# A change to a kernel

A Trainium2 kernel in Tile. Each change is traced through the code before it is run; then its result is given, and at the end why.

## The inputs

From the reference program:

~~~python
D_MODEL = 1024
BATCH = 1
SEQ = 128
DEPTH = 1
DEC_BATCH = 1
DEC_SEQ = 512
PAST_LEN = 128
GRID_W = 64
D_S5 = D_MODEL
S5_GROUP = 16
N_S5_GROUPS = D_S5 // S5_GROUP
S5_STATE = 64
D_POOL = D_MODEL // 2
POOL_WINDOWS = (2, 4, 8, 16)
N_POOL_GROUPS = len(POOL_WINDOWS)
POOL_GROUP = D_POOL // N_POOL_GROUPS
D_IN = D_S5 + D_POOL + 2 * D_MODEL
D_FF = 4 * D_MODEL
N_MOD = 6
DEEPNORM_ALPHA = (2.0 * DEPTH) ** 0.25
DEEPNORM_BETA = (8.0 * DEPTH) ** -0.25
LN_EPS = 1e-6
kernel_name = 'hybrid_s5_pool_diffusion_step'
_first_inputs = setup_inputs
_narrow_inputs = setup_inputs
~~~

The reference program's inputs, by name, type and shape:

~~~text
x_prompt: float32 [1, 128, 1024]
x_sample: float32 [1, 512, 1024]
state_s5: float32 [1, 1, 2, 2, 64, 64]
c: float32 [1, 1024]
c_ctx: float32 [1024]
w_ada: float32 [1, 1024, 6144]
b_ada: float32 [1, 6144]
w_in: float32 [1, 1024, 3584]
b_in: float32 [1, 3584]
s5_lam_re: float32 [1, 2, 64, 64]
s5_lam_im: float32 [1, 2, 64, 64]
s5_log_dt: float32 [1, 2, 64]
s5_b_re: float32 [1, 2, 64, 64, 16]
s5_b_im: float32 [1, 2, 64, 64, 16]
s5_c_re: float32 [1, 2, 64, 16, 64]
s5_c_im: float32 [1, 2, 64, 16, 64]
s5_d: float32 [1, 2, 1024]
w_glu: float32 [1, 1024, 1024]
b_glu: float32 [1, 1024]
w_proj_a: float32 [1, 1024, 1024]
w_pool: float32 [1, 4, 128, 128]
pool_scale: float32 [1, 512]
w_proj_b: float32 [1, 512, 1024]
w_out: float32 [1, 1024, 1024]
b_out: float32 [1, 1024]
ln1_g: float32 [1, 1024]
ln1_b: float32 [1, 1024]
w_mlp1: float32 [1, 1024, 4096]
b_mlp1: float32 [1, 4096]
w_mlp2: float32 [1, 4096, 1024]
b_mlp2: float32 [1, 1024]
ln2_g: float32 [1, 1024]
ln2_b: float32 [1, 1024]
~~~

## The kernel

This version passes the check below. Parts that the changes do not touch are left out, as marked.

~~~python
import math
from contextlib import ExitStack
import numpy as np
import concourse.bass as bass
import concourse.tile as tile
from concourse import mybir
from concourse._compat import with_exitstack
F32 = mybir.dt.float32
F32R = mybir.dt.float32r
I32 = mybir.dt.int32
AF = mybir.ActivationFunctionType
ALU = mybir.AluOpType
AX = mybir.AxisListType
P = 128
D = 1024
NT = 640
NTT = 5
KT = 8
TC = 8
NC = NT // TC
CP = 16
G = 64
ZS = NC + 1
FF = 4 * D
ALPHA = 2.0 ** 0.25
EPS = 1e-6
SEG = ((0, 320), (320, 320))
SEG_MLP = ((0, 384), (384, 256))
C_BIN, C_BADA, C_BGLU, C_PSC, C_BM1, C_N = 0, 28, 76, 84, 88, 120
@with_exitstack
def hybrid_kernel(ctx: ExitStack, tc: tile.TileContext, xin, cc, w_ada0, w_ada, w_in, w_glu, w_pa, w_pool, w_pb,
                  w_out, w_m1, w_m2, cols, rows, brow, lam, bpk, cpk, ddg, s0, cst, invc, out, nstate):
    nc = tc.nc
    V, S, T = nc.vector, nc.scalar, nc.tensor
    dma = nc.sync.dma_start
    cnt = [0]
    def nm(s):
        cnt[0] += 1
        return f"{s}_{cnt[0]}"
    keep = ctx.enter_context(tc.tile_pool(name="keep", bufs=1))
    wp = ctx.enter_context(tc.tile_pool(name="wp", bufs=3))
    hp = ctx.enter_context(tc.tile_pool(name="hp", bufs=8))
    dp = ctx.enter_context(tc.tile_pool(name="dp", bufs=1, space=bass.MemoryType.DRAM))
    s5ctx = ctx.enter_context(ExitStack())
    s5p = s5ctx.enter_context(tc.tile_pool(name="s5p", bufs=1))
    genctx = ctx.enter_context(ExitStack())
    genp = genctx.enter_context(tc.tile_pool(name="gen", bufs=1, side="right"))
    pp = [s5ctx.enter_context(tc.tile_pool(name="pp", bufs=2, space=bass.MemoryType.PSUM))]
    axn = [4]
    def hslot(shape, dtype, name):
        return hp.tile(shape, dtype, tag="h", name=nm(name))
    prectx = s5ctx.enter_context(ExitStack())
    sub = [prectx.enter_context(tc.tile_pool(name="pre", bufs=1))]
    def sub_tile(tag, bufs, pool=None):
        return lambda shape, name: (pool or sub[0]).tile(shape, F32, tag=tag, bufs=bufs, name=nm(name))
    mat4, half = sub_tile("m4", 6), sub_tile("u2", 7)
    def bank2(name="ps"):
        return pp[0].tile([P, 2, 512], F32, tag="mm", name=nm(name))
    def bank(name="ax"):
        return pp[0].tile([P, 512], F32, tag="ax", bufs=axn[0], name=nm(name))
    ident = keep.tile([P, P], F32, name="ident")
    colt = keep.tile([P, C_N], F32, name="colt")
    modc = keep.tile([P, 4, KT, 2], F32, name="modc")
    epst = keep.tile([P, 1], F32, name="epst")
    sc = keep.tile([P, KT, 32], F32, name="sc")
    cct = keep.tile([P, KT, 2], F32, name="cct")
    dd = genp.tile([P, 2, 256], F32, name="dd")
# ... lines 68 to 71 left out
    pws = sub[0].tile([P, G, TC], F32, name="pws")
    pqs = genp.tile([P, G, TC], F32, name="pqs")
    pwt = sub[0].tile([P, 2, G, TC], F32, name="pwt")
    pqt = genp.tile([P, 2, G, TC], F32, name="pqt")
    lmr = s5p.tile([P, 2, G], F32, name="lmr")
    lmi = s5p.tile([P, 2, G], F32, name="lmi")
    bm = genp.tile([P, G * 32 + 16], F32, name="bm")
    big0 = keep.tile([P, (ZS + 1) * 2 * G], F32, tag="big", bufs=1, name="big0")
    lamt = big0[:, 9728:9728 + 3 * G].rearrange("p (a g) -> p a g", a=3)
    nc.gpsimd.memset(bm[:, G * 32:], 0.0)
    def s5_angles():
        def exp_to(o, x):
            t = s5t([P, G])
            n = s5t([P, G])
            V.tensor_scalar(t, x, 1.4426950408889634, 12582912.0, op0=ALU.mult, op1=ALU.add)
            V.tensor_scalar(n, t, -12582912.0, None, op0=ALU.add)
            V.tensor_scalar(n, n, 127.0, -126.0, op0=ALU.min, op1=ALU.max)
            f = s5t([P, G])
            V.scalar_tensor_tensor(f, n, -0.693359375, x, op0=ALU.mult, op1=ALU.add)
            V.scalar_tensor_tensor(f, n, 2.12194440e-4, f, op0=ALU.mult, op1=ALU.add)
            V.tensor_scalar(t, f, 1.0 / 5040.0, None, op0=ALU.mult)
            for c in (1.0 / 720, 1.0 / 120, 1.0 / 24, 1.0 / 6, 0.5, 1.0):
                V.scalar_tensor_tensor(t, t, c, f, op0=ALU.add, op1=ALU.mult)
            V.tensor_scalar(n, n, 127.0, None, op0=ALU.add)
            e = sub[0].tile([P, G], I32, tag="s5i", bufs=1, name=nm("s5i"))
            V.tensor_copy(e, n)
            V.tensor_single_scalar(e, e, 23, op=ALU.logical_shift_left)
            V.scalar_tensor_tensor(o, t, 1.0, e.bitcast(F32), op0=ALU.add, op1=ALU.mult)
        scr = big0[:, 0:20 * G].rearrange("p (a g) -> p a g", g=G)
        idx = [0]
        def s5t(shape):
            i = idx[0]
            idx[0] += 1
            return scr[:, i, :]
        lr, li, ldt = lamt[:, 0], lamt[:, 1], lamt[:, 2]
        dt = s5t([P, G])
        exp_to(dt, ldt)
        th = s5t([P, G])
        V.tensor_tensor(th, li, dt, op=ALU.mult)
        rdt = s5t([P, G])
        V.tensor_tensor(rdt, lr, dt, op=ALU.mult)
        mag = s5t([P, G])
        exp_to(mag, rdt)
        ang = half([P, 2, 2, G], "ang")
        kq, r = ang[:, 0], ang[:, 1]
        V.tensor_scalar(kq[:, 0], th, 1.0 / (2 * math.pi), 0.25, op0=ALU.mult, op1=ALU.add)
        V.tensor_scalar(kq[:, 1], th, 1.0 / (2 * math.pi), None, op0=ALU.mult)
        V.tensor_scalar(kq, kq, 12582912.0, None, op0=ALU.add)
        V.tensor_scalar(kq, kq, -12582912.0, None, op0=ALU.add)
        thb = th.unsqueeze(1).broadcast_to([P, 2, G])
        V.scalar_tensor_tensor(r, kq, -6.28125, thb, op0=ALU.mult, op1=ALU.add)
        V.scalar_tensor_tensor(r, kq, -1.93500518798828125e-3, r, op0=ALU.mult, op1=ALU.add)
        V.scalar_tensor_tensor(r, kq, -3.0199159819567e-7, r, op0=ALU.mult, op1=ALU.add)
        V.tensor_scalar(r[:, 0], r[:, 0], math.pi / 2, None, op0=ALU.add)
        V.tensor_scalar(r, r, 3.1415925, -3.1415925, op0=ALU.min, op1=ALU.max)
        S.activation(r, r, AF.Sin)
        return s5t, lr, li, mag, r
    def s5_params(s5t, lr, li, mag, r):
        pw, tmp = [big0[:, 1280 + 1152 * i:2432 + 1152 * i].rearrange("p (a g k) -> p a g k", a=2, k=9) for i in range(2)]
        def cmul(o, a, b, n):
            ab = [a[i].broadcast_to([P, G, n]) for i in range(2)]
            t0, t1 = tmp[:, 0, :, 0:n], tmp[:, 1, :, 0:n]
            V.tensor_tensor(t0, ab[0], b[0], op=ALU.mult)
            V.tensor_tensor(t1, ab[1], b[1], op=ALU.mult)
            V.tensor_tensor(o[0], t0, t1, op=ALU.subtract)
            V.tensor_tensor(t0, ab[0], b[1], op=ALU.mult)
            V.tensor_tensor(t1, ab[1], b[0], op=ALU.mult)
            V.tensor_tensor(o[1], t0, t1, op=ALU.add)
        nc.gpsimd.memset(pw[:, 0, :, 0:1], 1.0)
        nc.gpsimd.memset(pw[:, 1, :, 0:1], 0.0)
        V.tensor_tensor(pw[:, 0, :, 1], mag, r[:, 0], op=ALU.mult)
        V.tensor_tensor(pw[:, 1, :, 1], mag, r[:, 1], op=ALU.mult)
        def pwr(a, b):
            return [pw[:, i, :, a:b] for i in range(2)]
        cmul(pwr(2, 3), pwr(1, 2), pwr(1, 2), 1)
        cmul(pwr(3, 5), pwr(2, 3), pwr(1, 3), 2)
        cmul(pwr(5, 9), pwr(4, 5), pwr(1, 5), 4)
        for i in range(2):
            S.copy(lmr[:, i], pw[:, 0, :, 8])
        S.mul(lmi[:, 0], pw[:, 1, :, 8], -1.0)
        S.copy(lmi[:, 1], pw[:, 1, :, 8])
        S.copy(pqt[0:64], pw[0:64, :, :, 1:9])
        S.copy(pqt[64:128], pw[64:128, :, :, 8:0:-1])
        den, dn2, lm1 = s5t([P, G]), s5t([P, G]), s5t([P, G])
        V.tensor_tensor(den, lr, lr, op=ALU.mult)
        V.tensor_tensor(dn2, li, li, op=ALU.mult)
        V.tensor_tensor(den, den, dn2, op=ALU.add)
        V.reciprocal(den, den)
        V.tensor_scalar(lm1, pw[:, 0, :, 1], -1.0, None, op0=ALU.add)
        cf = half([P, 2, G, 1], "cf")
        a, b = s5t([P, G]), s5t([P, G])
        V.tensor_tensor(a, lm1, lr, op=ALU.mult)
        V.tensor_tensor(b, pw[:, 1, :, 1], li, op=ALU.mult)
        V.tensor_tensor(a, a, b, op=ALU.add)
        V.tensor_tensor(cf[:, 0, :, 0], a, den, op=ALU.mult)
        V.tensor_tensor(a, pw[:, 1, :, 1], lr, op=ALU.mult)
        V.tensor_tensor(b, lm1, li, op=ALU.mult)
        V.tensor_tensor(a, a, b, op=ALU.subtract)
        V.tensor_tensor(cf[:, 1, :, 0], a, den, op=ALU.mult)
        pc = mat4([P, 2, G, 8], "pc")
        cmul([pc[:, 0], pc[:, 1]], [cf[:, 0], cf[:, 1]], pwr(0, 8), 8)
        S.copy(pwt[0:64], pc[0:64])
        S.copy(pwt[64:128], pc[64:128, :, :, ::-1])
        V.tensor_tensor(pws, pwt[:, 0], pwt[:, 1], op=ALU.add)
        V.tensor_tensor(pqs, pqt[:, 0], pqt[:, 1], op=ALU.add)
    class Ada:
        def __init__(self, mod, tile_of):
            self.mod, self.tile_of, self.k, self.ps, self.ws = mod, tile_of, 0, None, []
        def load(self, n=1):
            for _ in range(n):
                k = self.k + len(self.ws)
                if k < KT:
                    w = self.tile_of()
                    nc.gpsimd.dma_start(w, w_ada[self.mod, :, k * D:(k + 1) * D])
                    self.ws.append(w)
        def step(self, n=1):
            for _ in range(n):
                if not self.ws:
                    self.load()
                k, w = self.k, self.ws.pop(0)
                self.k += 1
                if k == 0:
                    self.ps = bank("psa")
                for q in range(4):
                    T.matmul(self.ps[32 * q:32 * q + 32, 0:256], sc[:, k, :], w[:, q * 256:(q + 1) * 256],
                             start=(k == 0), stop=(k == KT - 1), skip_group_check=True)
        def rows(self, row):
            S.copy(row, self.ps[:, 0:256])
            return row
        def cols(self, row, idx, plus_one):
            self.rows(row)
            ps = bank("psc")
            for f in range(2):
                T.transpose(ps[:, f * P:(f + 1) * P], row[:, f * P:(f + 1) * P], ident)
            src = ps[:, 0:256].rearrange("p (f q r) -> p q f r", f=2, q=4)[:, :, :, 0:2]
            b = colt[:, C_BADA + self.mod * KT:C_BADA + (self.mod + 1) * KT]
            b = b.rearrange("p (q f) -> p q f", q=4).unsqueeze(3).broadcast_to([P, 4, 2, 2])
            o = modc[:, idx].rearrange("p (q f) r -> p q f r", q=4)
            for r in range(2):
                V.scalar_tensor_tensor(o[:, :, :, r], src[:, :, :, r], 1.0 if plus_one else 0.0, b[:, :, :, r],
                                       op0=ALU.add, op1=ALU.add)
    def ln_st():
        return keep.tile([P, 2, 6], F32, tag="bnst", bufs=3, name=nm("st"))
    def ln_stats(x, mv):
        st = ln_st()
        for n in range(2):
            V.bn_stats(st[:, n, :], x[:, n * 512:(n + 1) * 512])
        V.bn_aggr(mv, st)
    def ln_scale(mv, n, tag):
        rs = keep.tile([P, 2, n], F32, tag=tag, bufs=3, name=nm("rs"))
        S.activation(rs[:, 0, :], mv[:, :, 1], AF.Sqrt, bias=epst)
        V.reciprocal(rs[:, 0, :], rs[:, 0, :])
        V.scalar_tensor_tensor(rs[:, 1, :], mv[:, :, 0], -1.0, rs[:, 0, :], op0=ALU.mult, op1=ALU.mult)
        return rs
    wa_h = lambda: hslot([P, D], F32, "wa")
    def shift_scale_load(q):
        ws = []
        for k2 in range(4):
            n = 4 * q + k2
            w = big0[:, 3584 + (n - 8) * 1024:3584 + (n - 7) * 1024] if 8 <= n < 14 else \
                wa_h() if n < 8 else wp.tile([P, D], F32, tag="wr", bufs=2, name=nm("wa"))
            dma(w, w_ada0[q, k2])
            ws.append(w.rearrange("p (k g c) -> p k g c", k=2, g=4))
        return ws
    def shift_scale(q):
        ps = bank("psa")
        for k2 in range(4):
            for kk in range(2):
                for g in range(4):
                    T.matmul(ps[32 * g:32 * g + 32, 0:P], sc[:, 2 * k2 + kk, :], wss[q][k2][:, kk, g, :],
                             start=(k2 + kk == 0), stop=(k2 + kk == 4), skip_group_check=True)
        row = half([P, P], "row")
        S.copy(row, ps[:, 0:P])
        pc = bank("psc")
        T.transpose(pc[:, 0:P], row, ident)
        src = pc[:, 0:P].rearrange("p (m f r) -> p m f r", m=2, f=2)
        for mod in range(2):
            b = colt[:, C_BADA + mod * KT + 2 * q:C_BADA + mod * KT + 2 * q + 2].unsqueeze(2).broadcast_to([P, 2, 2])
            V.scalar_tensor_tensor(modc[:, mod, 2 * q:2 * q + 2, :], src[:, mod, :, 0:2], float(mod), b,
                                   op0=ALU.add, op1=ALU.add)
# ... lines 252 to 260 left out
    mv5 = keep.tile([P, NTT, 2], F32, name="mv5")
# ... lines 262 to 264 left out
        S.activation(xs[t], xs[t], AF.Identity, scale=rs[:, 0, :], bias=rs[:, 1, :])
    def split(raw, hi, lo):
        S.copy(hi, raw)
        V.tensor_tensor(lo, raw, hi.bitcast(F32), op=ALU.subtract)
    def wsplit(src, n=D, to=None):
        raw = wp.tile([P, D], F32, tag="wr", bufs=2, name=nm("wr"))
        hl = wp.tile([P, 2, D], F32R, tag="wh", name=nm("wh")) if to is None else to
        dma(raw[:, 0:n], src)
        split(raw[:, 0:n], hl[:, 0, 0:n], hl[:, 1, 0:n])
        return hl
    PASS = ((0, 0), (0, 1), (1, 0))
    def mm_k(ps, hl, xk, k, nk, segs):
        for i, (wh, xh) in enumerate(PASS):
            for n, (o, ln) in enumerate(segs):
                T.matmul(ps[:, n, 0:ln], hl[:, wh, k * P:(k + 1) * P], xk[:, xh, o:o + ln],
                         start=(k == 0 and i == 0), stop=(k == nk - 1 and i == 2))
    def mm(hl, xk, segs=SEG):
        ps = bank2()
        for k in range(len(xk)):
            mm_k(ps, hl, xk[k], k, len(xk), segs)
        return ps
    def v2(ps):
        return ps[:, :, 0:320]
    def tv(t):
        return t.rearrange("p (n c) -> p n c", n=2)
    ud = dp.tile([KT, TC, P, NC], F32, name="ud")
    urd = dp.tile([KT, TC, P, NC], F32, name="urd")
    yd = dp.tile([KT, TC, P // 8, 8 * NC], F32, name="yd")
    sd = dp.tile([KT, 32, 4, 480], F32, name="sd")
    qd = dp.tile([KT, P, 16 * P], F32, name="qd")
    mbd = dp.tile([KT, P, NT], F32, name="mbd")
    gad = dp.tile([KT, P, NT], F32, name="gad")
    gbd = dp.tile([KT, P, NT], F32, name="gbd")
    ubd = dp.tile([4, P, NT], F32, name="ubd")
    def ua_evac(m, ps):
        uj = half([P, TC, NC], "uj")
        S.activation(uj[:, ::-1, :].rearrange("p j (n c) -> p j n c", n=2),
                     v2(ps).rearrange("p n (c j) -> p j n c", j=TC),
                     AF.Identity, bias=colt[:, C_BIN + m:C_BIN + m + 1])
        dma(ud[m].rearrange("j p c -> p j c"), uj)
        ur = half([P, TC, NC], "ujr")
        nc.gpsimd.tensor_copy(ur[:, :, 0:CP], uj[:, :, CP - 1::-1])
        nc.gpsimd.tensor_copy(ur[:, :, CP:NC], uj[:, :, NC - 1:CP - 1:-1])
        dma(urd[m].rearrange("j p c -> p j c"), ur)
    order_w, ready_w = [*range(2, 12), *range(20, 28), *range(12, 20)], []
    def next_w():
        while order_w and len(ready_w) < 2:
            ready_w.append(wsplit(w_in[order_w.pop(0)]))
        return ready_w.pop(0)
    hx = []
    hl0, hl1 = wsplit(w_in[0]), wsplit(w_in[1])
# ... lines 316 to 318 left out
    for k in range(KT):
# ... lines 320 to 322 left out
        T.transpose(pb[:, 0:P], xs[0][:, k * P:(k + 1) * P], ident)
        hf = half([P, NT], "hf")
        S.activation(hf[:, P:NT], pa, AF.Identity, scale=modc[:, 1, k, 0:1], bias=modc[:, 0, k, 0:1])
        S.activation(hf[:, 0:P], pb[:, 0:P], AF.Identity, scale=modc[:, 1, k, 1:2], bias=modc[:, 0, k, 1:2])
        hk = hslot([P, 2, NT], F32R, "hk")
        V.tensor_copy(hk[:, 0, :], hf)
        V.tensor_tensor(hk[:, 1, :], hf, hk[:, 0, :].bitcast(F32), op=ALU.subtract)
        hx.append(hk)
        if k % 2:
            if k < KT - 1:
                shift_scale(k // 2 + 1)
            if k == 1:
                ang = s5_angles()
            if k == 5:
                s5_params(*ang)
            for hl, pu in ((hl0, pu0), (hl1, pu1)):
                for kk in (k - 1, k):
                    mm_k(pu, hl, hx[kk], kk, KT, SEG)
    ua_evac(0, pu0)
    ua_evac(1, pu1)
    dma(dd, ddg)
    V.tensor_tensor(dd[:, 0, :], dd[:, 0, :], dd[:, 1, :], op=ALU.add)
    zt = keep.tile([P, (ZS + 1) // 2, 2, G, 2], F32, tag="big", bufs=1, name="zt")
    def state(n):
        return zt[:, n // 2, :, :, n % 2]
    nc.gpsimd.memset(state(0), 0.0)
    s0t = s5p.tile([P, 2, G], F32, name="s0t")
    dma(s0t, s0)
    oyt, bt = sub_tile("oy", 1, genp), sub_tile("b3", 3)
    c3t, qgt, sqt = sub_tile("c3", 2, genp), sub_tile("q5", 1, genp), sub_tile("sq", 1, genp)
    def outer(o, tab, tsum, cf, g0, n, sign):
        sh = [P, n, TC, 16]
        tr, ti, ts = [t[:, g0:g0 + n, :].unsqueeze(3).broadcast_to(sh) for t in (tab[:, 0], tab[:, 1], tsum)]
        c0, c1, c2 = [c.unsqueeze(2).broadcast_to(sh) for c in cf]
        o0, o1 = [o[:, :, r, :].rearrange("p l (s i) -> p l s i", i=16) for r in range(2)]
        y = oyt([P, 8, TC, 16], "oy")[:, 0:n]
        V.tensor_tensor(y, ts, c0, op=ALU.mult)
        V.tensor_tensor(o0, ti, c1, op=ALU.mult)
        V.tensor_tensor(o1, tr, c2, op=ALU.mult)
        V.tensor_tensor(o0, y, o0, op=ALU.subtract)
        if sign > 0:
            V.tensor_tensor(o1, o1, y, op=ALU.add)
        else:
            V.tensor_tensor(o1, o1, y, op=ALU.subtract)
    bmv = bm[:, 0:G * 32].rearrange("p (g b i) -> p g b i", g=G, b=2)
    us = {}
    def load_u(m):
        us_ = []
        for d in (ud, urd):
            u = half([P, 8, NC], "u")
            dma(u, d[m].rearrange("j (i g) c -> (j i) g c", g=8))
            us_.append(u)
        return us_
    def gen_in(e):
        b = bt([P, 4, 3, 16], "b")
        dma(b[:, :, 0:2, :], bpk[:, e])
        nc.gpsimd.tensor_tensor(b[:, :, 2, :], b[:, :, 0, :], b[:, :, 1, :], op=ALU.add)
        nc.gpsimd.tensor_tensor(b[:, :, 1, :], b[:, :, 1, :], b[:, :, 0, :], op=ALU.subtract)
        wt = mat4([P, 4, 2, P], "wt")
        outer(wt, pwt, pws, [b[:, :, i, :] for i in (0, 2, 1)], 4 * e, 4, 1)
        S.copy(bmv[0:64, 4 * e:4 * e + 4, :, :], wt[0:64, :, :, 0:16])
        S.copy(bmv[64:128, 4 * e:4 * e + 4, :, :], wt[64:128, :, :, P - 16:P])
        w = mat4([P, 4, 2, P], "w")
        for h in range(2):
            ps = bank("pst")
            for i in range(4):
                T.transpose(ps[:, i * P:(i + 1) * P], wt[:, 2 * h + i // 2, i % 2, :], ident)
            S.copy(w[:, 2 * h:2 * h + 2].rearrange("p a b c -> p (a b c)"), ps)
        return w
    def in_proj(e, w):
        m = e // 2
        if m not in us:
            us[m] = load_u(m)
        for h in range(2):
            ps = bank("psz")
            for r in range(2):
                for l in range(2):
                    o = (r * 2 + l) * NC
                    for d in range(2):
                        T.matmul(ps[64 * d:64 * d + 64, o:o + NC], w[:, 2 * h + l, r, 64 * d:64 * d + 64],
                                 us[m][d][:, (e % 2) * 4 + 2 * h + l, :], start=True, stop=True, skip_group_check=True)
            g0 = 4 * e + 2 * h
            pv = ps[:, 0:4 * NC].rearrange("p (r l c a) -> p r l c a", r=2, l=2, a=2)
            for a in range(2):
                S.copy(zt[:, a:a + NC // 2, :, g0:g0 + 2, 1 - a].rearrange("p c r l -> p r l c"), pv[:, :, :, :, a])
    def scan_step(s):
        ta = s5p.tile([P, 2, 2, G], F32, tag="ta", bufs=2, name=nm("ta"))
        tb = s5p.tile([P, 2, 2, G], F32, tag="tb", bufs=2, name=nm("tb"))
        if 0 < s < CP:
            cur, nxt = [zt[:, n // 2:n // 2 + CP // 2 + 1:CP // 2, :, :, n % 2] for n in (s, s + 1)]
            lr_, li_ = [q.unsqueeze(1).broadcast_to([P, 2, 2, G]) for q in (lmr, lmi)]
            a, b, swp = ta, tb, cur[:, :, ::-1, :]
        else:
            cur, nxt = state(CP + s) if s else s0t, state(CP + 1 + s)
            lr_, li_ = lmr, lmi
            a, b, swp = ta[:, 0], tb[:, 0], cur[:, ::-1, :]
        V.tensor_tensor(a, lr_, cur, op=ALU.mult)
        V.tensor_tensor(b, li_, swp, op=ALU.mult)
        V.tensor_tensor(a, a, nxt, op=ALU.add)
        V.tensor_tensor(nxt, a, b, op=ALU.add)
    qs, outs, tms = {}, {}, {}
    def gen_q(m):
        c = c3t([P, 8, 3, 16], "c")
        dma(c[:, :, 0:2, :].rearrange("p (a l) r i -> p a l r i", a=2), cpk[:, 2 * m:2 * m + 2])
        nc.gpsimd.tensor_tensor(c[:, :, 2, :], c[:, :, 0, :], c[:, :, 1, :], op=ALU.add)
        q = qgt([P, 8, 2, 160], "q")
        for o in (0, 144):
            S.copy(q[:, :, 0, o:o + 16], c[:, :, 0, :])
            S.mul(q[:, :, 1, o:o + 16], c[:, :, 1, :], -1.0)
        nc.gpsimd.tensor_tensor(c[:, :, 1, :], c[:, :, 0, :], c[:, :, 1, :], op=ALU.subtract)
        outer(q[:, :, :, 16:144], pqt, pqs, [c[:, :, i, :] for i in (0, 2, 1)], 8 * m, 8, -1)
        dma(qd[m].rearrange("p (l r c) -> p l r c", l=8, r=2), q[:, :, :, 16:144])
        qs[m] = q
    def gen_t(m):
        ps2 = bank2("psq")
        pss = [ps2[:, 0], ps2[:, 1]]
        for gq in range(2):
            e, q = 2 * m + gq, qs[m][:, 4 * gq:4 * gq + 4]
            for r in range(2):
                c0 = 4 * e * 32 + r * 16
                for fb in range(2):
                    d = slice(64 * fb, 64 * fb + 64)
                    for l in range(4):
                        T.matmul(pss[fb][32 * l:32 * l + 32, gq * P:gq * P + P], bm[d, c0 + 32 * l:c0 + 32 * l + 32],
                                 q[d, l, r, 32 * fb:32 * fb + P],
                                 start=(r == 0 and gq == 0), stop=(r == 1), skip_group_check=True)
        sq = sqt([P, 2, 240], "sq")
        fw, bw = [ps[:, 0:256].rearrange("p (a b) -> p a b", a=2) for ps in pss]
        S.copy(sq[:, :, 0:112], bw[:, :, 0:112])
        S.copy(sq[:, :, 128:240], fw[:, :, 16:P])
        V.tensor_tensor(sq[:, :, 112:128], fw[:, :, 0:16],
                        dd[:, 0, 32 * m:32 * m + 32].rearrange("p (a b) -> p a b", a=2), op=ALU.add)
        V.tensor_tensor(sq[:, :, 112:128], sq[:, :, 112:128], bw[:, :, 112:P], op=ALU.add)
        dma(sd[m].rearrange("i l a -> l i a"), sq.rearrange("p a b -> p (a b)"))
    def load_out(e):
        m = e // 2
        if e % 2 == 0:
            tm = tmt([P, 4, 2, P], "tm")
            src = sd[m, 0:16].rearrange("i l (a b) -> i (l a) b", a=2)[:, :, 0:P]
            src = bass.AP(tensor=src.tensor, offset=src.offset, ap=[[16, TC]] + [list(d) for d in src.ap])
            dma(tm.rearrange("p l a f -> p (l a) f"), src)
            tms[m] = tm
        q = qt([P, 4, 2, P], "q")
        dma(q.rearrange("p l r c -> p (l r c)"), qd[m][:, (e % 2) * 1024:(e % 2) * 1024 + 1024])
        u = ut([P, 4, NC], "u")
        for hf, d in enumerate((ud, urd)):
            dma(u[64 * hf:64 * hf + 64], d[m, 4 * hf:4 * hf + 4].rearrange("j (i g) c -> (j i) g c", g=8)
                [:, (e % 2) * 4:(e % 2) * 4 + 4, :])
        outs[e] = q, u
    def out_proj(e):
        m, tm = e // 2, tms[e // 2]
        q, u = outs.pop(e)
        y = yt([P, 4, NC], "y")
        pss = [bank("psy"), bank("psy")]
        for l in range(4):
            for i in range(3):
                for hf in range(2):
                    d = slice(64 * hf, 64 * hf + 64)
                    o = pss[hf][:, l * NC:(l + 1) * NC]
                    if i < 2:
                        T.matmul(o, q[d, l, i, :], zt[d, 0:NC // 2, i, 4 * e + l, :], start=(i == 0), stop=False,
                                 skip_group_check=True)
                    else:
                        T.matmul(o, tm[d, l, e % 2, :], u[d, l, :], start=False, stop=True, skip_group_check=True)
        pf, pb = [ps[:, 0:4 * NC].rearrange("p (l c) -> p l c", l=4) for ps in pss]
        S.copy(y, pf)
        V.tensor_tensor(y[:, :, 0:CP], y[:, :, 0:CP], pb[:, :, CP - 1::-1], op=ALU.add)
        V.tensor_tensor(y[:, :, CP:NC], y[:, :, CP:NC], pb[:, :, NC - 1:CP - 1:-1], op=ALU.add)
        dma(yd[m].rearrange("j h f -> (j h) f")[:, (e % 2) * 4 * NC:(e % 2) * 4 * NC + 4 * NC],
            y.rearrange("p a b -> p (a b)"))
    def plain(m, func, dst):
        ps = mm(next_w(), hx)
        g = gt([P, NT], "g")
        S.activation(tv(g), v2(ps), func, bias=colt[:, C_BIN + m:C_BIN + m + 1])
        dma(dst, g)
    gt = half
    fillers = [(8 + i, AF.Identity, ubd[i]) for i in range(4)] + [(20 + i, AF.Sigmoid, gbd[i]) for i in range(8)] + \
              [(12 + i, AF.Sigmoid, gad[i]) for i in range(8)]
    def halves():
        while fillers:
            m, func, dst = fillers.pop(0)
            hl, ps = next_w(), bank2()
            for k in range(KT):
                mm_k(ps, hl, hx[k], k, KT, SEG)
                if k == 3:
                    yield
            g = gt([P, NT], "g")
            S.activation(tv(g), v2(ps), func, bias=colt[:, C_BIN + m:C_BIN + m + 1])
            dma(dst, g)
            yield
    def fill(n):
        for _ in range(n):
            if fillers:
                plain(*fillers.pop(0))
    wq = []
    def more_in(n, lead=0):
        for _ in range(n):
            if len(wq) < 16:
                wq.append(gen_in(len(wq)))
            if nin[0] < len(wq) - lead:
                in_proj(nin[0], wq[nin[0]])
                nin[0] += 1
    nin = [0]
    gen_q(0)
    for m in range(2, 8):
        ua_evac(m, mm(next_w(), hx))
        more_in(2, 1)
        if m in (4, 6):
            gen_t(m // 2 - 2)
            gen_q(m // 2 - 1)
    more_in(2)
    fill(1)
    gen_t(2)
    gen_q(3)
    more_in(3)
    prectx.close()
    sub[0] = s5ctx.enter_context(tc.tile_pool(name="post", bufs=1, reuse_waits="tile"))
    qt, tmt = sub_tile("q", 4), sub_tile("tm", 3)
    ut, yt, gt, yvt = sub_tile("uu", 4), sub_tile("y", 2), sub_tile("u2", 4), sub_tile("yv", 2)
    def segs_of(t):
        return t[:, 648:776], t[:, 0:640].rearrange("p (r c) -> p r c", c=80)[:, :, 8:72]
    def flat_of(t):
        return t[:, 0:P], t[:, P:NT].rearrange("p (r c) -> p r c", c=64)
    E = nc.gpsimd
    ybx, npp = [], [0]
    def pool_mix(gi):
        u = pool3([P, 784], "ub")
        if gi == 0:
            E.tensor_copy(u[:, 0:2 * G].rearrange("p (a g) -> p a g", a=2), state(NC - 1))
        E.memset(u, 0.0)
        for uv, dv in zip(segs_of(u), flat_of(ubd[gi])):
            nc.gpsimd.dma_start(uv, dv)
        ic = pool2([P, NT], "ic")
        nc.gpsimd.dma_start(ic, invc[gi:gi + 1, :].broadcast_to([P, NT]))
        yield
        s, lo, hi = u, 0, 784
        for lv in range(gi + 1):
            n = pool3([P, 784], "us")
            d0, d1 = ((1, 0), (1, 1), (2, 2), (4, 4))[lv]
            a, b_ = lo + d0, hi - d1
            E.tensor_tensor(n[:, a:b_], s[:, a - d0:b_ - d0], s[:, a + d1:b_ + d1], op=ALU.add)
            s, lo, hi = n, a, b_
        p = ic
        for sv, uv, iv in zip(segs_of(s), segs_of(u), flat_of(ic)):
            E.tensor_tensor(iv, sv, iv, op=ALU.mult)
            E.tensor_tensor(iv, iv, uv, op=ALU.subtract)
        pls.append(p)
        yield
    def pool_map(gi, p, wph):
        ph = hslot([P, 2, NT], F32R, "ph")
        split(p, ph[:, 0, :], ph[:, 1, :])
        ps = bank2()
        mm_k(ps, wph[:, :, gi * P:(gi + 1) * P], ph, 0, 1, SEG)
        f = gt([P, NT], "yb")
        S.activation(tv(f), v2(ps), AF.Identity, scale=colt[:, C_PSC + gi:C_PSC + gi + 1])
        yb = hslot([P, 2, NT], F32R, "ybx")
        split(f, yb[:, 0, :], yb[:, 1, :])
        ybx.append(yb)
    def pool_proj(m):
        gb = gt([P, NT], "gb")
        dma(gb, gbd[m])
        ps = mm(wsplit(w_pb[m], 512), ybx)
        V.tensor_tensor(tv(gb), v2(ps), tv(gb), op=ALU.mult)
        dma(mbd[m], gb)
    vx = []
    def gelu(m):
        y = gt([P, TC, NC], "yn")
        dma(y, yd[m].rearrange("j h (g c) -> (h g) j c", g=8))
        f = yvt([P, NT], "vf")
        S.activation(f.rearrange("p (c j) -> p c j", j=TC), y.rearrange("p j c -> p c j"), AF.Gelu_apprx_tanh)
        vh = hslot([P, 2, NT], F32R, "vx")
        split(f, vh[:, 0, :], vh[:, 1, :])
        vx.append(vh)
    for s in range(NC - CP - 1):
        scan_step(s)
        if s == CP - 1:
            last = s5p.tile([P, 2, 2, G], F32, tag="ta", bufs=2, name="last")[:, 0]
            S.copy(last, state(CP))
            dma(nstate, last)
            S.copy(state(CP), s0t)
        if s % 11 == 3 and s < 50:
            gen_t(3 + s // 11)
            if s < 40:
                gen_q(4 + s // 11)
        if s % 4 == 0 and s < 61:
            fill(1)
    genctx.close()
    mixctx = ctx.enter_context(ExitStack())
    mixp = mixctx.enter_context(tc.tile_pool(name="mix", bufs=1, side="right", reuse_waits="tile"))
    pool3, pool2 = sub_tile("u", 4, mixp), sub_tile("p", 4, mixp)
    for e in range(4):
        load_out(e)
    part = halves()
    wph = wsplit(w_pool, 512)
    pls, mixing = [], [pool_mix(gi) for gi in range(4)]
    next(mixing[0])
    for gi in range(4):
        if gi < 3:
            next(mixing[gi + 1])
        next(mixing[gi])
    for e in range(16):
        out_proj(e)
        if e + 4 < 16:
            load_out(e + 4)
        if e < 6:
            next(part)
        if 5 <= e < 9:
            pool_map(e - 5, pls[e - 5], wph)
        if e > 8:
            pool_proj(npp[0])
            npp[0] += 1
        if e % 2 and e > 4:
            gelu(e // 2 - 2)
    gelu(6)
    pool_proj(7)
    gelu(7)
    mixctx.close()
    s5ctx.close()
    xp = ctx.enter_context(tc.tile_pool(name="xp", bufs=2, reuse_waits="tile"))
    pp[0] = ctx.enter_context(tc.tile_pool(name="pq", bufs=3, space=bass.MemoryType.PSUM, reuse_waits="tile"))
    axn[0] = 2
    sub[0] = ctx.enter_context(tc.tile_pool(name="xq", bufs=1, reuse_waits="tile"))
    x4 = sub_tile("x4", 9)
    def w8(shape, dtype, name):
        return xp.tile(shape, dtype, tag="w8", name=nm(name))
    def w10(name, n=4 * 320):
        t = xp.tile([P, 8 * 320], F32R, tag="w10", bufs=3, name=nm(name))
        return t[:, 0:2 * n].rearrange("p (a c) -> p a c", a=2)
    def brow_tile(src, tile_of, name="brow"):
        t = tile_of([P, D], name)
        dma(t, src.broadcast_to([P, D]))
        return t
    def row_tile():
        return sub[0].tile([P, 256], F32, tag="row", bufs=1, name=nm("row"))
    grd = dp.tile([2, P, 256], F32, name="grd")
    def gates(ada, i):
        row, br = row_tile(), x4([P, 256], "br")
        dma(br, rows[ada.mod].rearrange("(q f) -> q f", q=4).unsqueeze(1).broadcast_to([4, 32, 256]))
        V.tensor_tensor(row, ada.ps[:, 0:256], br, op=ALU.add)
        dma(grd[i], row)
        gs = []
        for r in range(2):
            g = xp.tile([P, D], F32, tag="gate", bufs=2, name=nm("gate"))
            dma(g.rearrange("p (q f) -> p q f", q=4),
                grd[i].rearrange("(q r) f -> r q f", q=4)[r:r + 1].broadcast_to([P, 4, 256]))
            gs.append(g)
        return gs
    gx = keep.tile([P, KT, 2, NT], F32R, tag="big", bufs=1, name="gx")
# ... lines 671 to 674 left out
    def ahead(n):
        for _ in range(n):
            if loads:
                loads.pop(0).load()
# ... lines 679 to 685 left out
        ps = gps[m] if m < 2 else mm(wsplit(w_glu[m]), vx)
# ... lines 687 to 692 left out
        S.activation(tv(sgm), v2(ps), AF.Sigmoid, bias=colt[:, C_BGLU + m:C_BGLU + m + 1])
        vf = x4([P, NT], "vf")
        V.tensor_tensor(vf, vx[m][:, 0, :].bitcast(F32), vx[m][:, 1, :].bitcast(F32), op=ALU.add)
        V.tensor_tensor(vf, vf, sgm, op=ALU.mult)
# ... lines 697 to 700 left out
    x1s = []
# ... lines 702 to 706 left out
    for m in range(KT):
        ga = x4([P, NT], "ga")
        dma(ga, gad[m])
        gb = x4([P, NT], "gb")
        dma(gb, mbd[m])
        ps = mm(wsplit(w_pa[m]), [gx[:, k] for k in range(KT)])
        V.tensor_tensor(tv(ga), v2(ps), tv(ga), op=ALU.mult)
        V.tensor_tensor(ga, ga, gb, op=ALU.add)
        mk = hslot([P, 2, NT], F32R, "mx")
        split(ga, mk[:, 0, :], mk[:, 1, :])
        mx.append(mk)
        ada4.step(1)
        ada4.load(1)
        if m < NTT:
            tmp = x4([P, D], "tmp")
            V.tensor_tensor(tmp, bo, g2[0 if m else 1], op=ALU.mult)
            V.scalar_tensor_tensor(x1s[m], x1s[m], ALPHA, tmp, op0=ALU.mult, op1=ALU.add)
    ada4.cols(row_tile(), 3, True)
    def add_gated(x, g, ps, c0, c1):
        V.tensor_tensor(ps, ps, g[:, c0:c1], op=ALU.mult)
        V.tensor_tensor(x[:, c0:c1], x[:, c0:c1], ps, op=ALU.add)
    def ln_mv():
        return keep.tile([P, 2], F32, tag="mv", bufs=4, name=nm("mv"))
    def inv_std(mv):
        rs = keep.tile([P, 1], F32, tag="rs", bufs=4, name=nm("rs"))
        S.activation(rs, mv[:, 1:2], AF.Sqrt, bias=epst)
        V.reciprocal(rs, rs)
        return rs
    def ln_affine(x, mv, g, b, parts=1, done=None):
        rs = inv_std(mv)
        w = D // parts
        for i in range(parts):
            c = slice(i * w, (i + 1) * w)
            V.scalar_tensor_tensor(x[:, c], x[:, c], mv[:, 0:1], g[:, c], op0=ALU.subtract, op1=ALU.mult)
            V.scalar_tensor_tensor(x[:, c], x[:, c], rs, b[:, c], op0=ALU.mult, op1=ALU.add)
            if done:
                done(c)
    h2 = keep.tile([P, 2, KT, NT], F32R, tag="big", bufs=1, name="h2")
# ... lines 745 to 747 left out
        wo.append(wsplit(w_out[k], to=None if k < 3 else w8([P, 2, D], F32R, "wo") if k < 5 else w10("wo", D)))
    for t in range(NTT):
        st = 0 if t else 1
        x = x1s[t]
        ps = bank2()
# ... lines 753 to 764 left out
        tmp = x4([P, D], "tmp")
# ... lines 766 to 779 left out
    def mlp_in(m):
        ps = mm(wsplit(w_m1[m]), h2k, SEG_MLP)
        return mlp_act(m, [ps[:, n, 0:ln] for n, (_, ln) in enumerate(SEG_MLP)])
    def mlp_act(m, pss):
        fr = x4([P, NT], "fr")
        for (o, ln), ps in zip(SEG_MLP, pss):
            S.activation(fr[:, o:o + ln], ps, AF.Relu, bias=colt[:, C_BM1 + m:C_BM1 + m + 1])
        V.tensor_tensor(fr, fr, fr, op=ALU.mult)
        f = hslot([P, 2, NT], F32R, "fx")
        split(fr, f[:, 0, :], f[:, 1, :])
        return f
# ... lines 791 to 803 left out
    HN = NT // 2
    rq = {}
    def rhs_sums():
        b11, b12, b21, b22 = [h2[:, :, 4 * i:4 * i + 4, j * HN:(j + 1) * HN] for i in range(2) for j in range(2)]
        t1, t2, t4 = [w10("t").rearrange("p a (k c) -> p a k c", k=4) for _ in range(3)]
        rq.update(b11=b11, b21=b21, b22=b22, t1=t1, t2=t2, t3=b12, t4=t4)
        def whole(b, k):
            f = x4([P, 2, HN], "bf")
            V.tensor_tensor(f, b[:, 0, k:k + 2].bitcast(F32), b[:, 1, k:k + 2].bitcast(F32), op=ALU.add)
            return f
        def put(t, k, f):
            split(f, t[:, 0, k:k + 2], t[:, 1, k:k + 2])
        for k in (0, 2):
            f12, f11 = whole(b12, k), whole(b11, k)
            V.tensor_tensor(f11, f12, f11, op=ALU.subtract)
            put(t1, k, f11)
            yield
            f22 = whole(b22, k)
            V.tensor_tensor(f12, f22, f12, op=ALU.subtract)
            put(b12, k, f12)
            yield
            V.tensor_tensor(f22, f22, f11, op=ALU.subtract)
            put(t2, k, f22)
            yield
            f21 = whole(b21, k)
            V.tensor_tensor(f21, f21, f22, op=ALU.subtract)
            put(t4, k, f21)
            yield
    def lhs_pair(m):
        raws = []
        for i in range(2):
            r = wp.tile([P, D], F32, tag="wr", bufs=2, name=nm("wr"))
# ... lines 836 to 838 left out
        wa_ = wp.tile([P, 2, D], F32R, tag="wh", name=nm("wh"))
# ... lines 840 to 849 left out
        w22 = wp.tile([P, 2, D], F32R, tag="wh", name=nm("wh"))
        split(a22, w22[:, 0, 0:512], w22[:, 1, 0:512])
        return (wa_, 0), (wa_, 512), (w12, 0), (w12, 512), (w34, 0), (w34, 512), (w22, 0)
    def mlp_pair(m):
        a11, a12, w2_, w1_, w3_, w4_, a22 = lhs_pair(m)
        def prod(ps, w, b, start=True, stop=True):
            hl, c = w
            for k in range(4):
                for i, (wh, xh) in enumerate(PASS):
                    T.matmul(ps, hl[:, wh, c + k * P:c + (k + 1) * P], rq[b][:, xh, k, :],
                             start=(start and k == 0 and i == 0), stop=(stop and k == 3 and i == 2),
                             skip_group_check=True)
        px, p6 = bank("psx")[:, 0:HN], bank("psx")[:, 0:HN]
        p57 = bank2()
        p5, p7 = p57[:, 0, 0:HN], p57[:, 1, 0:HN]
        f0, f1 = x4([P, 2, HN], "fr"), x4([P, 2, HN], "fr")
        prod(px, a11, "b11")
        S.copy(f1[:, 0], px)
        prod(p6, w2_, "t2")
        V.tensor_tensor(f1[:, 0], p6, f1[:, 0], op=ALU.add)
        prod(p5, w1_, "t1")
        prod(p7, w3_, "t3")
        V.tensor_tensor(f1[:, 1], p7, f1[:, 0], op=ALU.add)
        V.tensor_tensor(f1[:, 1], p5, f1[:, 1], op=ALU.add)
        prod(px, a12, "b21", start=False)
        bias = [colt[:, C_BM1 + m + i:C_BM1 + m + i + 1] for i in range(2)]
        S.activation(f0[:, 0], px, AF.Relu, bias=bias[0])
        prod(p5, w4_, "b22", start=False)
        V.tensor_tensor(f0[:, 1], p5, f1[:, 0], op=ALU.add)
        S.activation(f0[:, 1], f0[:, 1], AF.Relu, bias=bias[0])
        prod(p7, a22, "t4", start=False)
        V.tensor_tensor(f1[:, 0], p7, f1[:, 0], op=ALU.add)
        S.activation(f1, f1, AF.Relu, bias=bias[1])
        out_ = []
        for fr in (f0, f1):
            S.activation(fr, fr, AF.Square)
            f = hslot([P, 2, NT], F32R, "fx")
            split(fr.rearrange("p a c -> p (a c)"), f[:, 0, :], f[:, 1, :])
            out_.append(f)
        return out_
    def mlp_in8(m):
        return [f for i in range(0, 8, 2) for f in mlp_pair(m + i)]
    def residual():
        for t in range(NTT):
            tmp = x4([P, D], "tmp")
            V.tensor_tensor(tmp, b2, g5[0 if t else 1], op=ALU.mult)
            V.scalar_tensor_tensor(x1s[t], x1s[t], ALPHA, tmp, op0=ALU.mult, op1=ALU.add)
    for qf in range(3):
        if qf == 0:
            ada5.load(2)
            fx = mlp_first()
            for i, n in ((5, 3), (6, 3), (7, 2)):
                ada5.step(n)
                if i == 7:
                    g5 = gates(ada5, 1)
                    b2 = brow_tile(brow[3:4, :], x4)
                fx.append(mlp_in(i))
        else:
            fx = mlp_in8(qf * 8)
        sums = rhs_sums() if qf == 0 else iter(())
        for fh in range(2):
            pa, pb, pc_ = bank2(), bank2(), bank("ps4")
            pt = [pa[:, 0], pa[:, 1], pb[:, 0], pb[:, 1], pc_]
            for kp in range(4):
                hl = wsplit(w_m2[fh, qf * 4 + kp])
                next(sums, None)
                if qf + fh == 0 and kp == 1:
                    residual()
                for kk in range(2):
                    k = 2 * kp + kk
                    for t in range(NTT):
                        for i, (wh, xh) in enumerate(PASS):
                            T.matmul(pt[t], fx[k][:, xh, t * P:(t + 1) * P], hl[:, wh, kk * 512:(kk + 1) * 512],
                                     start=(k == 0 and i == 0), stop=(k == 7 and i == 2))
            for t in range(NTT):
                add_gated(x1s[t], g5[0 if t else 1], pt[t], fh * 512, fh * 512 + 512)
    fx = mlp_in8(24)
    lg2, lb2 = brow_tile(brow[4:5, :], x4), brow_tile(brow[5:6, :], x4)
    hls = [wsplit(w_m2[i % 2, 12 + i // 2], to=None if i < 3 else w8([P, 2, D], F32R, "wl") if i < 5 else w10("wl", D)) for i in range(8)]
    for t in range(NTT):
        last = t == NTT - 1
        if t == 0:
            ps2 = bank2()
            ps = [ps2[:, 0], ps2[:, 1]]
        else:
            ps = [bank("pse")] + ([bank2()[:, 0], bank2()[:, 0]] if last else [bank("pse")])
        parts = [(0, 0, 512), (1, 0, 256), (1, 256, 256)] if last else [(0, 0, 512), (1, 0, 512)]
        x = x1s[t]
        for k, n in [(k, n) for k in range(8) for n in range(2)] if t == 0 else \
                [(k, n) for n in range(len(parts)) for k in range(8)]:
            fh, o, ln = parts[n]
            hl, o_ = hls[(k // 2) * 2 + fh], (k % 2) * 512 + o
            for i, (wh, xh) in enumerate(PASS):
# ... lines 943 to 945 left out
        stt = keep.tile([P, len(parts), 6], F32, tag="bnst3" if last else "bnst", bufs=1 if last else 3, name=nm("st"))
        for n, (fh, o, ln) in enumerate(parts):
# ... lines 948 to 956 left out
def _pack(x_prompt, x_sample, state_s5, c, c_ctx, w_ada, b_ada, w_in, b_in,
# ... lines 958 to 960 left out
    A = {k: np.asarray(v) for k, v in locals().items()}
# ... lines 962 to 965 left out
    def mt(w):
        k, n = w.shape
        return ca(w.reshape(k // P, P, n // P, P).transpose(2, 1, 0, 3).reshape(n // P, P, k))
    def col(v):
        return v.reshape(-1, P).T
# ... lines 971 to 1003 left out
    for gi, w in enumerate((2, 4, 8, 16)):
        for n, sl in ((128, slice(0, 128)), (64, slice(128, NT))):
            t = np.arange(n)
            cn = np.clip(t - w // 2 + w, 0, n) - np.clip(t - w // 2, 0, n)
            inv[gi, sl] = np.tile((1.0 / cn).astype(np.float32), (sl.stop - sl.start) // n)
    o['invc'] = inv
    return o
_OUTS = [((NTT, P, D), 'float32'), ((P, 2, G), 'float32')]
def kernel(**inputs):
# ... lines 1013 to 1018 left out
    for name, a in packed.items():
        arrays[f"in_{name}_dram"] = a
        args.append(nc.dram_tensor(f"in_{name}_dram", a.shape, mybir.dt.from_np(a.dtype), kind="ExternalInput").ap())
    for i, (shape, dtype) in enumerate(_OUTS):
        args.append(nc.dram_tensor(f"out_{i}_dram", shape, mybir.dt.from_np(np.dtype(dtype)), kind="ExternalOutput").ap())
# ... lines 1024 to 1027 left out
    st = np.asarray(r.results[0]["out_1_dram"]).reshape(2, 64, 2, G)
# ... lines 1029 to 1031 left out
~~~

## The check

Each version is built for the chip and then run in the instruction-level simulator with its race detector on. The run must end, and the outputs must be finite and agree with the reference within bounds. A version can fail by a data race, a semaphore race, a deadlock, NaN or inf, wrong values, a read of memory that it has not written, or a refusal by the build. The simulator fills memory that was never written with NaN and refuses most reads of bytes that still belong to an earlier tile. Tile gives a tile its slot at its first write; tiles of one tag take their slots in the order in which the code first writes them, while other ready work may be reordered; a deadlock over slots is found when the kernel is built.

## Change 1, to the kernel above

~~~diff
--- before.py
+++ after.py
@@ -112,7 +112,8 @@
         V.tensor_tensor(rdt, lr, dt, op=ALU.mult)
         mag = s5t([P, G])
         exp_to(mag, rdt)
-        ang = half([P, 2, 2, G], "ang")
+        ang = scr[:, idx[0]:idx[0] + 4, :].rearrange("p (a b) g -> p a b g", a=2)
+        idx[0] += 4
         kq, r = ang[:, 0], ang[:, 1]
         V.tensor_scalar(kq[:, 0], th, 1.0 / (2 * math.pi), 0.25, op0=ALU.mult, op1=ALU.add)
         V.tensor_scalar(kq[:, 1], th, 1.0 / (2 * math.pi), None, op0=ALU.mult)
@@ -303,8 +304,8 @@
                      AF.Identity, bias=colt[:, C_BIN + m:C_BIN + m + 1])
         dma(ud[m].rearrange("j p c -> p j c"), uj)
         ur = half([P, TC, NC], "ujr")
-        nc.gpsimd.tensor_copy(ur[:, :, 0:CP], uj[:, :, CP - 1::-1])
-        nc.gpsimd.tensor_copy(ur[:, :, CP:NC], uj[:, :, NC - 1:CP - 1:-1])
+        S.copy(ur[:, :, 0:CP], uj[:, :, CP - 1::-1])
+        S.copy(ur[:, :, CP:NC], uj[:, :, NC - 1:CP - 1:-1])
         dma(urd[m].rearrange("j p c -> p j c"), ur)
     order_w, ready_w = [*range(2, 12), *range(20, 28), *range(12, 20)], []
     def next_w():
@@ -333,13 +334,12 @@
                 shift_scale(k // 2 + 1)
             if k == 1:
                 ang = s5_angles()
-            if k == 5:
-                s5_params(*ang)
             for hl, pu in ((hl0, pu0), (hl1, pu1)):
                 for kk in (k - 1, k):
                     mm_k(pu, hl, hx[kk], kk, KT, SEG)
     ua_evac(0, pu0)
     ua_evac(1, pu1)
+    s5_params(*ang)
     dma(dd, ddg)
     V.tensor_tensor(dd[:, 0, :], dd[:, 0, :], dd[:, 1, :], op=ALU.add)
     zt = keep.tile([P, (ZS + 1) // 2, 2, G, 2], F32, tag="big", bufs=1, name="zt")
@@ -348,7 +348,7 @@
     nc.gpsimd.memset(state(0), 0.0)
     s0t = s5p.tile([P, 2, G], F32, name="s0t")
     dma(s0t, s0)
-    oyt, bt = sub_tile("oy", 1, genp), sub_tile("b3", 3)
+    oyt, bt = sub_tile("oy", 1, genp), sub_tile("b3", 2)
     c3t, qgt, sqt = sub_tile("c3", 2, genp), sub_tile("q5", 1, genp), sub_tile("sq", 1, genp)
     def outer(o, tab, tsum, cf, g0, n, sign):
         sh = [P, n, TC, 16]
@@ -365,7 +365,7 @@
         else:
             V.tensor_tensor(o1, o1, y, op=ALU.subtract)
     bmv = bm[:, 0:G * 32].rearrange("p (g b i) -> p g b i", g=G, b=2)
-    us = {}
+    us, bs = {}, [None]
     def load_u(m):
         us_ = []
         for d in (ud, urd):
@@ -374,10 +374,12 @@
             us_.append(u)
         return us_
     def gen_in(e):
-        b = bt([P, 4, 3, 16], "b")
-        dma(b[:, :, 0:2, :], bpk[:, e])
-        nc.gpsimd.tensor_tensor(b[:, :, 2, :], b[:, :, 0, :], b[:, :, 1, :], op=ALU.add)
-        nc.gpsimd.tensor_tensor(b[:, :, 1, :], b[:, :, 1, :], b[:, :, 0, :], op=ALU.subtract)
+        if e % 2 == 0:
+            b = bs[0] = bt([P, 8, 3, 16], "b")
+            dma(b[:, :, 0:2, :].rearrange("p (a l) r i -> p a l r i", a=2), bpk[:, e:e + 2])
+            V.tensor_tensor(b[:, :, 2, :], b[:, :, 0, :], b[:, :, 1, :], op=ALU.add)
+            V.tensor_tensor(b[:, :, 1, :], b[:, :, 1, :], b[:, :, 0, :], op=ALU.subtract)
+        b = bs[0][:, 4 * (e % 2):4 * (e % 2) + 4]
         wt = mat4([P, 4, 2, P], "wt")
         outer(wt, pwt, pws, [b[:, :, i, :] for i in (0, 2, 1)], 4 * e, 4, 1)
         S.copy(bmv[0:64, 4 * e:4 * e + 4, :, :], wt[0:64, :, :, 0:16])
@@ -424,12 +426,12 @@
     def gen_q(m):
         c = c3t([P, 8, 3, 16], "c")
         dma(c[:, :, 0:2, :].rearrange("p (a l) r i -> p a l r i", a=2), cpk[:, 2 * m:2 * m + 2])
-        nc.gpsimd.tensor_tensor(c[:, :, 2, :], c[:, :, 0, :], c[:, :, 1, :], op=ALU.add)
+        V.tensor_tensor(c[:, :, 2, :], c[:, :, 0, :], c[:, :, 1, :], op=ALU.add)
         q = qgt([P, 8, 2, 160], "q")
         for o in (0, 144):
             S.copy(q[:, :, 0, o:o + 16], c[:, :, 0, :])
             S.mul(q[:, :, 1, o:o + 16], c[:, :, 1, :], -1.0)
-        nc.gpsimd.tensor_tensor(c[:, :, 1, :], c[:, :, 0, :], c[:, :, 1, :], op=ALU.subtract)
+        V.tensor_tensor(c[:, :, 1, :], c[:, :, 0, :], c[:, :, 1, :], op=ALU.subtract)
         outer(q[:, :, :, 16:144], pqt, pqs, [c[:, :, i, :] for i in (0, 2, 1)], 8 * m, 8, -1)
         dma(qd[m].rearrange("p (l r c) -> p l r c", l=8, r=2), q[:, :, :, 16:144])
         qs[m] = q
@@ -498,13 +500,13 @@
     gt = half
     fillers = [(8 + i, AF.Identity, ubd[i]) for i in range(4)] + [(20 + i, AF.Sigmoid, gbd[i]) for i in range(8)] + \
               [(12 + i, AF.Sigmoid, gad[i]) for i in range(8)]
-    def halves():
+    def thirds():
         while fillers:
             m, func, dst = fillers.pop(0)
             hl, ps = next_w(), bank2()
             for k in range(KT):
                 mm_k(ps, hl, hx[k], k, KT, SEG)
-                if k == 3:
+                if k in (2, 5):
                     yield
             g = gt([P, NT], "g")
             S.activation(tv(g), v2(ps), func, bias=colt[:, C_BIN + m:C_BIN + m + 1])
@@ -523,10 +525,11 @@
                 in_proj(nin[0], wq[nin[0]])
                 nin[0] += 1
     nin = [0]
-    gen_q(0)
     for m in range(2, 8):
         ua_evac(m, mm(next_w(), hx))
         more_in(2, 1)
+        if m == 3:
+            gen_q(0)
         if m in (4, 6):
             gen_t(m // 2 - 2)
             gen_q(m // 2 - 1)
@@ -585,9 +588,13 @@
         V.tensor_tensor(tv(gb), v2(ps), tv(gb), op=ALU.mult)
         dma(mbd[m], gb)
     vx = []
-    def gelu(m):
+    yns = []
+    def load_y(m):
         y = gt([P, TC, NC], "yn")
         dma(y, yd[m].rearrange("j h (g c) -> (h g) j c", g=8))
+        yns.append(y)
+    def gelu():
+        y = yns.pop(0)
         f = yvt([P, NT], "vf")
         S.activation(f.rearrange("p (c j) -> p c j", j=TC), y.rearrange("p j c -> p c j"), AF.Gelu_apprx_tanh)
         vh = hslot([P, 2, NT], F32R, "vx")
@@ -612,7 +619,7 @@
     pool3, pool2 = sub_tile("u", 4, mixp), sub_tile("p", 4, mixp)
     for e in range(4):
         load_out(e)
-    part = halves()
+    part = thirds()
     wph = wsplit(w_pool, 512)
     pls, mixing = [], [pool_mix(gi) for gi in range(4)]
     next(mixing[0])
@@ -624,18 +631,22 @@
         out_proj(e)
         if e + 4 < 16:
             load_out(e + 4)
-        if e < 6:
+        if e < 9:
             next(part)
         if 5 <= e < 9:
             pool_map(e - 5, pls[e - 5], wph)
         if e > 8:
             pool_proj(npp[0])
             npp[0] += 1
+        if e % 2 == 0 and e > 3:
+            load_y(e // 2 - 2)
         if e % 2 and e > 4:
-            gelu(e // 2 - 2)
-    gelu(6)
+            gelu()
+    load_y(6)
+    gelu()
+    load_y(7)
     pool_proj(7)
-    gelu(7)
+    gelu()
     mixctx.close()
     s5ctx.close()
     xp = ctx.enter_context(tc.tile_pool(name="xp", bufs=2, reuse_waits="tile"))
@@ -722,9 +733,12 @@
             V.tensor_tensor(tmp, bo, g2[0 if m else 1], op=ALU.mult)
             V.scalar_tensor_tensor(x1s[m], x1s[m], ALPHA, tmp, op0=ALU.mult, op1=ALU.add)
     ada4.cols(row_tile(), 3, True)
-    def add_gated(x, g, ps, c0, c1):
+    def add_gated(x, g, ps, c0, c1, scale=None):
         V.tensor_tensor(ps, ps, g[:, c0:c1], op=ALU.mult)
-        V.tensor_tensor(x[:, c0:c1], x[:, c0:c1], ps, op=ALU.add)
+        if scale is None:
+            V.tensor_tensor(x[:, c0:c1], x[:, c0:c1], ps, op=ALU.add)
+        else:
+            V.scalar_tensor_tensor(x[:, c0:c1], x[:, c0:c1], scale, ps, op0=ALU.mult, op1=ALU.add)
     def ln_mv():
         return keep.tile([P, 2], F32, tag="mv", bufs=4, name=nm("mv"))
     def inv_std(mv):
@@ -889,11 +903,17 @@
         return out_
     def mlp_in8(m):
         return [f for i in range(0, 8, 2) for f in mlp_pair(m + i)]
-    def residual():
+    def biases():
+        b2 = brow_tile(brow[3:4, :], x4)
+        bg = []
+        for st in range(2):
+            t = x4([P, D], "bg")
+            V.tensor_tensor(t, b2, g5[st], op=ALU.mult)
+            bg.append(t)
+            yield
         for t in range(NTT):
-            tmp = x4([P, D], "tmp")
-            V.tensor_tensor(tmp, b2, g5[0 if t else 1], op=ALU.mult)
-            V.scalar_tensor_tensor(x1s[t], x1s[t], ALPHA, tmp, op0=ALU.mult, op1=ALU.add)
+            V.tensor_tensor(x1s[t], x1s[t], bg[0 if t else 1], op=ALU.add)
+            yield
     for qf in range(3):
         if qf == 0:
             ada5.load(2)
@@ -902,19 +922,16 @@
                 ada5.step(n)
                 if i == 7:
                     g5 = gates(ada5, 1)
-                    b2 = brow_tile(brow[3:4, :], x4)
                 fx.append(mlp_in(i))
         else:
             fx = mlp_in8(qf * 8)
-        sums = rhs_sums() if qf == 0 else iter(())
+        sums = rhs_sums() if qf == 0 else biases() if qf == 1 else iter(())
         for fh in range(2):
             pa, pb, pc_ = bank2(), bank2(), bank("ps4")
             pt = [pa[:, 0], pa[:, 1], pb[:, 0], pb[:, 1], pc_]
             for kp in range(4):
                 hl = wsplit(w_m2[fh, qf * 4 + kp])
                 next(sums, None)
-                if qf + fh == 0 and kp == 1:
-                    residual()
                 for kk in range(2):
                     k = 2 * kp + kk
                     for t in range(NTT):
@@ -922,7 +939,7 @@
                             T.matmul(pt[t], fx[k][:, xh, t * P:(t + 1) * P], hl[:, wh, kk * 512:(kk + 1) * 512],
                                      start=(k == 0 and i == 0), stop=(k == 7 and i == 2))
             for t in range(NTT):
-                add_gated(x1s[t], g5[0 if t else 1], pt[t], fh * 512, fh * 512 + 512)
+                add_gated(x1s[t], g5[0 if t else 1], pt[t], fh * 512, fh * 512 + 512, ALPHA if qf == 0 else None)
     fx = mlp_in8(24)
     lg2, lb2 = brow_tile(brow[4:5, :], x4), brow_tile(brow[5:6, :], x4)
     hls = [wsplit(w_m2[i % 2, 12 + i // 2], to=None if i < 3 else w8([P, 2, D], F32R, "wl") if i < 5 else w10("wl", D)) for i in range(8)]
~~~

### Trace

**Step 1: the hunks in order.**
- `s5_angles`: `ang` moves from tag `u2` to four rows of `scr` in `big0`.
- `ua_evac`: two reversed copies move from GpSimd to ScalarE.
- `s5_params(*ang)` moves from k == 5 to after both `ua_evac` calls.
- `bt`: tag `b3` goes from 3 to 2 bufs, and its tile grows from `[P,4,3,16]` to `[P,8,3,16]`. `gen_in` loads one per pair of e, with its adds on VectorE.
- `gen_q`: two GpSimd ops move to VectorE. `gen_q(0)` moves to m == 3.
- `halves` becomes `thirds`, with yields at k 2, 5 and the end. The driver becomes `e < 9`.
- `gelu` splits into `load_y` and `gelu` (tag `u2`).
- `add_gated` gains `scale`. `residual` becomes the generator `biases`, run at qf == 1.

**Step 2: does `ang` stay inside `scr`?** `scr` has 20 rows (`big0[:, 0:20 * G]`). The `s5t` calls are: dt 1, first `exp_to` 3 (total 4), th, rdt, mag (7), second `exp_to` 3 (10). Rows 10 to 13 are `ang`. In `s5_params`, den, dn2 and lm1 take 14 to 16, and a and b take 17 and 18. The last index is 18, below 20. `pw` starts at column 1280 and `tmp` at 2432, the `w` loads start at 3584, and `lamt` starts at 9728. Nothing overlaps `r` between k == 1 and its reads.

**Step 3: does the late `s5_params` lose `big0`?** `zt` shares tag `big` with bufs=1, and its first write is `nc.gpsimd.memset(state(0), 0.0)`, traced after `s5_params(*ang)`. The release of `big0` covers the later reads. Outside `s5_params`, the tables `pwt`, `pws`, `pqt`, `pqs`, `lmr` and `lmi` are first read in `gen_in(0)`, `gen_q(0)` and `scan_step`, all later. `pc` takes an `m4` slot before the first `wt`. This closes.

**Step 4: engine moves.** `uj`, `ur`, `b` and `c` are all SBUF, fp32, and legal on ScalarE or VectorE. In-place ops such as `b[:, :, 1, :]` name the same elements in input and output. This closes.

**Step 5: `gen_in` pairs.** `more_in(2,1)` at m == 2 calls `gen_in(0)`, which loads `bpk[:, 0:2]`, then `gen_in(1)`, which takes rows 4:8 of the same tile. Six trips give 12, `more_in(2)` gives 14, and `more_in(3)` gives 16; its third call generates nothing. The last pair is 14, 15. Each odd e reads what its even partner wrote.

**Step 6: space.** `b3` goes from 2304 to 3072 bytes. Pre: m4 24576, u2 17920, pws 2048, pwt 4096, s5i 256, b3 3072, sum 51968. Gen: dd 2048, pqs 2048, pqt 4096, bm 8256, oy 4096, c3 3072, q5 10240, sq 1920, sum 35776. hp 40960, wp 32768, s5p 5632. Keep is about 45150 with small tags padded. The total is about 212250, against 208 KiB = 212992, which is the usable size the Trainium skill's SBUF page gives approximately. It appears to fit by some 700 bytes, but left-out lines prevent an exact total, so a small doubt remains.

**Step 7: `gen_q(0)` at m == 3.** `gen_t(0)` runs at m == 4 and reads `qs[0]` before `gen_q(1)` takes the single `q5` slot. `bm` for e 0 and 1 is written at m == 2. This closes.

**Step 8: how many fillers reach `thirds`?** The list has 4 + 8 + 8 = 20. `fill(1)` before `prectx.close()` takes 1. In the scan, s runs 0 to 62, and `s % 4 == 0 and s < 61` holds for 0, 4, ..., 60, which is 16. That leaves 3. The old generator needed 6 steps, matching `e < 6`. The new one needs 9, matching `e < 9`: filler A at e 0 to 2, B at e 3 to 5, C at e 6 to 8.

**Step 9: who holds tag `h` meanwhile?** `hp` has bufs=8, and `hx` holds eight tiles of tag `h`. Each filler runs `mm_k(ps, hl, hx[k], k, KT, SEG)` for all k. Previously the last read of `hx` was traced at e == 5, in `next(part)`, before `pool_map(0)`. Now filler C reads `hx[0..2]` at e 6, `hx[3..5]` at e 7 and `hx[6..7]` at e 8. `pool_map` still starts at `5 <= e < 9`, and its first line is `ph = hslot([P, 2, NT], F32R, "ph")`, a ninth `h` tile. No `hx` slot can be free for it before C's matmuls.

**Step 10: could the scheduler run filler C first and free the slot?** C's matmuls write `bank2()`, tag `mm`, bufs=2. First writes of tag `mm` follow code order: A (e 0), B (e 3), `pool_map(0)`'s `ps` (e 5), then C's `ps` (e 6). So C's first matmul must come after `pool_map(0)`'s first matmul. That matmul reads `ph`, and `ph` is written by `split(p, ph[:, 0, :], ph[:, 1, :])`, which needs an `h` slot. Every `h` slot is an `hx` tile that C has yet to read. The chain is: `ph` waits for a release of `hx`; that release waits for C's matmuls; C's `ps` waits for `pool_map(0)`'s `ps`; that waits for `ph`. The cycle is closed and does not depend on timing. The `vx` tile of `gelu()` at e == 5 also asks for an `h` slot before C is traced.

**Step 11: `load_y` indices.** `load_y(e // 2 - 2)` at e == 4 loads 0, and e == 5 pops it. At e == 14 it loads 5, and e == 15 pops it; 6 and 7 follow. `yd[m]` is complete after `out_proj(2m + 1)`, three steps earlier. Four `u2` slots suffice for a `yn` kept over one step. This closes apart from the cycle.

**Step 12: residual and bias.** At qf == 0 both halves of x are scaled by ALPHA once. `biases` yields 2 + 5 times, and qf == 1 makes 8 `next` calls, so all five tiles receive `b2 * g5` once. x becomes ALPHA*x + gated sum + bias, as before. `g5` exists since i == 7 of qf == 0. This closes.

**Step 13: weighing.** The slot cycle between tags `h` and `mm` at e == 5 is certain on every schedule and is met when the kernel is built. The SBUF total is only a slight doubt. The forecast is a deadlock over slots, found by the build.

Verdict before the run: it deadlocks (chance of passing: 4 in 100).

### Result

The version deadlocked.

~~~text
DeadlockException: Deadlock detected!
Tile ph_558_4045 (needed by I-4046, InstTensorCopy from kernel.py::268) is waiting for a slot of tag 'h' of pool 'hp' (bufs=8); all of that tag's slots are held by hk_38_253, hk_42_266, hk_51_388, hk_55_401, hk_62_477, hk_66_490, hk_73_566, hk_77_579.
Tile wh_618_4399 (needed by I-4401, InstTensorCopy from kernel.py::268) is waiting for a slot of tag 'wh' of pool 'wp' (bufs=3); all of that tag's slots are held by wh_497_3642, wh_543_3913, wh_606_4322.
Tile wr_636_4540 (needed by I-4542, InstDMACopy from kernel.py::273) is waiting for a slot of tag 'wr' of pool 'wp' (bufs=2); all of that tag's slots are held by wr_617_4398, wr_627_4470.
If the tiles on a line above must be live at the same time, raise bufs= for their tag or give some of them another tag.
  line 1041, in kernel: with _tile.TileContext(nc) as tc:
~~~

## Trying a fix

Steps 9 and 10 found this: `ph_558` waits on tag `h`, whose 8 slots are the eight `hk` tiles. The `wh_618` and `wr_636` lines are likely later weight loads queued behind it. The last filler must finish by e == 5; leaving two fillers makes six thirds suffice.

~~~diff
--- before.py
+++ after.py
@@ -535,5 +535,5 @@
             gen_q(m // 2 - 1)
     more_in(2)
-    fill(1)
+    fill(2)
     gen_t(2)
     gen_q(3)
@@ -632,5 +632,5 @@
         if e + 4 < 16:
             load_out(e + 4)
-        if e < 9:
+        if e < 6:
             next(part)
         if 5 <= e < 9:
~~~

2 + 16 fillers run early, leaving 20 - 18 = 2, so six thirds end at e == 5, before `pool_map(0)`. Then `hx` is free for `ph`, `ybx` and `vx`. Later `vx` tiles wait for `pool_proj(7)`, whose `gb` still finds a `u2` slot beside `yn` 6 and 7. The patch adds no tile storage. The tight SBUF total of step 6 and any fault hidden behind the deadlock remain as small risks. Chance of passing: 87 in 100.

The patched version passed the check.

The run confirms that with two fillers left the slot cycle is gone; the patched version was not run on a chip. This cures the fault and keeps thirds, giving up their spread over e 6 to 8. "must finish by e == 5" is too strong: an alternative, not tested, is to start `pool_map` after the third filler, with `pool_proj`, which reads all four `ybx` tiles, moved behind it. The reading of `wh_618` and `wr_636` was a guess, marked "likely".

## Why change 1 failed

The rule, from the check's text, is that tiles of one tag are first written in code order. It bars the third filler's `mm` tile from overtaking that of `pool_map(0)`, which needs a slot of tag `h` that this filler's reads still hold. Before the change, six steps for three fillers ended at e == 5 with `next(part)`, which stands ahead of `pool_map` in the loop.

On a chip. The build stops while the instructions are being ordered, so no program exists and nothing reaches a chip.

The trace in hindsight. Steps 8 to 10 decided it.

Step 11 is false in "three steps earlier": that holds for m 0 to 5, but `load_y(7)` comes right after the loop whose last trip runs `out_proj(15)`, which completes `yd[7]`. The dependency through `yd` still orders the load.

Step 10's remark on the `vx` tile at e == 5 is true but, by the code, no second fault: the third filler's `mm` tile does not wait behind `vx`, which could wait until the filler has read `hx`. In the patched version the last filler ends ahead of that `gelu()`, so its run does not test this. Step 6 rested on an estimated keep and left-out lines; the patched version, with those pools unchanged, passed, which settles that doubt.

To carry over. When work that reads long-held tiles is spread over more loop trips, check that its last read is still traced before the first new tile of that full tag, and if not, whether another tag's first-write order keeps it from running earlier.
